# A change to a kernel

A Trainium2 kernel in raw Bass. Each change is traced through the code before it is run; then its result is given, and at the end why.

## The inputs

From the reference program:

~~~python
D_MODEL = 1024
BATCH = 1
SEQ = 2048
DEPTH = 1
DEC_BATCH = 1
DEC_SEQ = 32
PAST_LEN = 512
CHUNK = 64
PAST_CHUNKS = 8
ATT_WINDOW = PAST_CHUNKS * CHUNK
BAND = ATT_WINDOW + CHUNK
MIX_W = D_MODEL
ATT_W = MIX_W // 2
CONV_W = MIX_W - ATT_W
HEAD_DIM = 64
N_HEADS = ATT_W // HEAD_DIM
REL_CLIP = 128
N_REL = 2 * REL_CLIP + 1
CONV_WIDTH = 31
CONV_HIST = CONV_WIDTH - 1
D_FF = -(-8 * D_MODEL // (3 * 256)) * 256
PLE_DIM = 256
IN_COLS = 3 * ATT_W + 2 * CONV_W
EPS = 1e-6
NEG = -1e30
kernel_name = 'hybrid_chunk_attn_conformer_conv_step'
_drawn_inputs = setup_inputs
def setup_inputs(seed: int = 0) -> dict:
    key = jax.random.key(seed)
    ks = jax.random.split(key, 23)
    rows = min(ATT_WINDOW, PAST_LEN)
    def nrm(k, shape, scale):
        return jax.random.normal(k, shape, jnp.float32) * scale
    return {
        'x_prompt': nrm(ks[0], (BATCH, SEQ, D_MODEL), 1.0),
        'x_sample': nrm(ks[1], (DEC_BATCH, DEC_SEQ, D_MODEL), 1.0),
        'p_prompt': nrm(ks[2], (DEPTH, BATCH, SEQ, PLE_DIM), 1.0),
        'p_sample': nrm(ks[3], (DEPTH, DEC_BATCH, DEC_SEQ, PLE_DIM), 1.0),
        'cache_k': nrm(ks[4], (DEPTH, DEC_BATCH, rows, N_HEADS, HEAD_DIM), 1.0),
        'cache_v': nrm(ks[5], (DEPTH, DEC_BATCH, rows, N_HEADS, HEAD_DIM), 0.5),
        'state_conv': nrm(ks[6], (DEPTH, DEC_BATCH, CONV_HIST, CONV_W), 0.5),
        'g_mix': 1.0 + nrm(ks[7], (DEPTH, D_MODEL), 0.02),
        'w_in': nrm(ks[8], (DEPTH, D_MODEL, IN_COLS), D_MODEL ** -0.5),
        'q_gain': 1.0 + nrm(ks[9], (DEPTH, HEAD_DIM), 0.02),
        'k_gain': 1.0 + nrm(ks[10], (DEPTH, HEAD_DIM), 0.02),
        'rel_bias': nrm(ks[11], (DEPTH, N_HEADS, N_REL), 0.1),
        'conv_w': nrm(ks[12], (DEPTH, CONV_WIDTH, CONV_W), CONV_WIDTH ** -0.5),
        'conv_b': nrm(ks[13], (DEPTH, CONV_W), 0.01),
        'conv_ln_g': 1.0 + nrm(ks[14], (DEPTH, CONV_W), 0.02),
        'conv_ln_b': nrm(ks[15], (DEPTH, CONV_W), 0.01),
        'w_out': nrm(ks[16], (DEPTH, MIX_W, D_MODEL), MIX_W ** -0.5),
        'g_ffn': 1.0 + nrm(ks[17], (DEPTH, D_MODEL), 0.02),
        'w_gate_up': nrm(ks[18], (DEPTH, D_MODEL, 2 * D_FF), D_MODEL ** -0.5),
        'w_down': nrm(ks[19], (DEPTH, D_FF, D_MODEL), D_FF ** -0.5),
        'g_ple': 1.0 + nrm(ks[20], (DEPTH, D_MODEL), 0.02),
        'w_ple_gate': nrm(ks[21], (DEPTH, D_MODEL, D_MODEL), D_MODEL ** -0.5),
        'w_ple_proj': nrm(ks[22], (DEPTH, PLE_DIM, D_MODEL), PLE_DIM ** -0.5),
    }
def setup_inputs(seed=0):
    import zlib
    import numpy as np
    out = dict(_drawn_inputs(seed))
    spreads = {}
    factors = {'q_gain': 31.469,
     'rel_bias': 8.0,
     'conv_b': 7.398,
     'conv_ln_g': 6.148,
     'conv_ln_b': 25.997,
     'g_ffn': 4.444,
     'g_ple': 64.0}
    for name, (base, spread) in spreads.items():
        noise = np.random.default_rng([zlib.crc32(name.encode()), seed]).standard_normal(out[name].shape)
        drawn = base * np.exp(spread * noise) if base else spread * noise
        out[name] = __import__('jax').numpy.asarray(drawn.astype(out[name].dtype))
    for name, factor in factors.items():
        out[name] = (out[name] * factor).astype(out[name].dtype)
    return out
~~~

## The kernel

This version passes the check below. Parts that the changes do not touch are left out, as marked.

~~~python
from contextlib import ExitStack
import concourse.bass as bass
from concourse import mybir
F32 = mybir.dt.float32
F32R = mybir.dt.float32r
ACT = mybir.ActivationFunctionType
ALU = mybir.AluOpType
AX = mybir.AxisListType
P = 128
D = 1024
SEQ, DEC = 2048, 32
NT = SEQ + DEC
NB = 5
N = NT // NB
KD = D // P
AW = 512
CT = AW // P
HEADS, HD = 8, 64
CHUNK, PAST = 64, 512
# ... lines 20 to 26 left out
TG = 104
NG = N // TG
# ... lines 29 to 31 left out
CW = 32
NCH = N // CW
BW = 5 * P
EXT = 767
def build(nc, t):
    with ExitStack() as ctx:
        def sb(name, shape, dt=F32, until=None):
            return (until or ctx).enter_context(nc.sbuf_tensor(name, shape, dt))
        def dram(name, shape, dt):
            return nc.dram_tensor(name, shape, dt, kind="Internal").ap()
        c = {
            "vec": sb("vec", [P, NVEC]), "ones": sb("ones", [P, P]), "ident": sb("ident", [P, P]),
            "eps": sb("eps", [P, 1]), "gq8": sb("gq8", [P, 1]),
            "gw": sb("gw", [P, CT, NCH, HIST + CW]),
# ... lines 46 to 54 stand in the diff
        with ExitStack() as middle:
            c["bias"] = sb("bias", [P, HEADS, BW], until=middle)
# ... lines 57 to 63 left out
def gw_load(sp, t, gw, w, ch, arrived):
    rows = t["o_g"].rearrange("(c p) n -> p c n", p=P)
    at = w * N + ch * CW if ch < NCH - 1 else w * N + ((w >> 2) * HIST + ch * CW)
# ... lines 67 to 101 left out
    mm = None
# ... lines 103 to 112 left out
        self.lo = ctx.enter_context(nc.sbuf_tensor(f"{tag}w_lo", [P, 2, kmax, P], F32R))
# ... lines 114 to 117 left out
    def load(self, sp, src, slot, kts):
        sp.dma_start(self.raw[:, slot, 0:kts, :].rearrange("p k c -> p (k c)"), src).then_inc(self.loaded[slot], 16)
    def high(self, act, v, pair, slot, kts):
        act.wait_ge(self.loaded[slot], pair * 16 + 16)
        act.wait_ge(self.used, v + 1)
        self.nc.scalar.activation(self.hi[:, slot, 0:kts, :], self.raw[:, slot, 0:kts, :],
                                  ACT.Copy).then_inc(self.hi_done, 1)
    def low(self, pool, v, slot, kts):
        pool.wait_ge(self.hi_done, v + 1)
        self.nc.gpsimd.tensor_tensor(self.lo[:, slot, 0:kts, :], self.raw[:, slot, 0:kts, :],
                                     self.hi[:, slot, 0:kts, :].bitcast(F32), ALU.subtract).then_inc(self.lo_done, 1)
def wrapped(b):
    return (b + 1) % NB
def project(nc, t, c, s):
    NU = 20
    QK, VU, GU = 8, 8, 12
    FIN = 10
    with ExitStack() as ctx:
        def sb(name, shape, dt=F32):
            return ctx.enter_context(nc.sbuf_tensor("a_" + name, shape, dt))
        def ps(name, shape):
            return ctx.enter_context(nc.psum_tensor("a_" + name, shape, F32))
        def sem(name):
            return ctx.enter_context(nc.semaphore("a_" + name))
# ... lines 142 to 153 left out
        zn = sb("zn", [P, 2, N])
# ... lines 155 to 161 stand in the diff
        room = c["gw"][:, :, :, :].rearrange("p c a b -> p (c a b)")
        cr, crh, crl = room[:, 0:CQ], room[:, CQ:2 * CQ].bitcast(F32R), room[:, 2 * CQ:3 * CQ].bitcast(F32R)
        zero = sb("zero", [P, CT, HIST])
        acc = ps("acc", [P, 2, 512])
        ps_rs = ps("ps_rs", [P, 512])
        ps_ss = ps("ps_ss", [P, 512])
        ps_bc = ps("ps_bc", [P, 2, 512])
        ps_vt = ps("ps_vt", [P, 2, 512])
# ... lines 170 to 175 left out
        v_tr, v_out, vh_out, vl_out = sem("v_tr"), sem("v_out"), sem("vh_out"), sem("vl_out")
        sig_out, glu_out = sem("sig_out"), sem("glu_out")
        st_qk = [sem("st_q"), sem("st_k")]
        st_v = sem("st_v")
# ... lines 180 to 191 left out
        def _(sp):
# ... lines 193 to 201 left out
            sp.dma_start(c["bias"][:, :, :], bass.AP(ext.tensor, P - 1, [[EXT - 1, P], [P * EXT, HEADS], [1, BW]])).then_inc(c["bias_in"], 16)
            sp.dma_start(t["o_ck"], t["ck_rows"]).then_inc(passed, 16)
            sp.dma_start(t["o_cv"], t["cv_rows"]).then_inc(passed, 16)
# ... lines 205 to 214 stand in the diff
                    if i == 2:
                        sp.wait_ge(x_hi, b * KD + KD)
                        sp.wait_ge(x_lo, b * KD + KD)
                        sp.dma_start(x[:, :, :].rearrange("p k n -> p (k n)"),
                                     t["x"][bass.ds(wrapped(b) * P, P), :]).then_inc(x_in, 16)
# ... lines 220 to 224 left out
                    if i == 9:
                        sp.wait_ge(cr_lo, b + 2)
                        for dst, src in ((s["ch"], crh), (s["cl"], crl)):
                            sp.dma_start(dst[:, bass.ds((b % 4) * CQ, CQ)], src.bitcast(F32)).then_inc(st_cr, 16)
                    if FIN <= i < FIN + QK:
                        j = i - FIN
# ... lines 231 to 244 stand in the diff
                        m = (i - GU) // 2
                        sp.wait_ge(glu_out, b * CT + (m + 2))
                        rows, cut = slice(m * P, (m + 1) * P), N - DEC
                        sp.dma_start(t["o_g"][rows, bass.ds(b * N + HIST, cut)],
                                     glu[:, m % 2, 0:cut]).then_inc(st_glu[m % 2], 16)
                        sp.dma_start(t["o_g"][rows, bass.ds(b * N + (b >> 2) * HIST + (HIST + cut), DEC)],
# ... lines 251 to 263 stand in the diff
                act.wait_ge(x_in, n_in)
                nc.scalar.activation(xsq[:, :, :], x[:, :, :], ACT.Square).then_inc(x_sq, 1)
            def split_x(k):
                nc.scalar.activation(uh[:, k, :], x[:, k, :], ACT.Identity,
                                     scale=vec[:, V_GMIX + k:V_GMIX + k + 1]).then_inc(x_hi, 1)
            def sqrt_rs(n):
                act.wait_ge(rs_mm, n)
                nc.scalar.activation(sd[:, :], ps_rs[:, 0:N], ACT.Sqrt, scale=1.0 / D,
                                     bias=c["eps"][:, :]).then_inc(rs_sd, 1)
# ... lines 273 to 281 left out
            with act.Fori(0, NB) as b:
                for i in range(NU):
# ... lines 284 to 305 left out
                    if i == QK:
                        act.wait_ge(ss_mm, b * QK + QK)
                        nc.scalar.activation(sd16[:, :], ps_ss[0:16, 0:N], ACT.Sqrt, scale=1.0 / HD,
                                             bias=c["eps"][0:16, :]).then_inc(ss_sd, 1)
                        sqrt_rs(b + 2)
                    if i == QK + 1:
                        act.wait_ge(ss_r, b + 1)
                        nc.scalar.activation(r16h[:, :], r16[:, :], ACT.Copy).then_inc(r_hi, 1)
# ... lines 314 to 323 stand in the diff
                        act.wait_ge(zn_out, b * QK + (j + 1))
                        nc.scalar.activation(znh[:, q, :], zn[:, q, :], ACT.Copy).then_inc(znh_out, 1)
# ... lines 326 to 338 left out
        def _(dve):
# ... lines 340 to 359 left out
            with dve.Fori(0, NB) as b:
                for i in range(NU):
# ... lines 362 to 380 left out
                    if i == QK + 1:
                        dve.wait_ge(r_hi, b + 1)
                        nc.vector.tensor_tensor(r16l[:, :], r16[:, :], r16h[:, :].bitcast(F32), ALU.subtract).then_inc(r_lo, 1)
                    if i == 7:
                        dve.wait_ge(cr_hi, b + 1)
                        nc.vector.tensor_tensor(crl, cr, crh.bitcast(F32), ALU.subtract).then_inc(cr_lo, 1)
                    if i == QK:
                        dve.wait_ge(ss_sd, b + 1)
# ... lines 389 to 406 stand in the diff
                        dve.wait_ge(znh_out, b * QK + (j + 1))
                        nc.vector.tensor_tensor(znl[:, q, :], zn[:, q, :], znh[:, q, :].bitcast(F32),
                                                ALU.subtract).then_inc(znl_out, 1)
# ... lines 410 to 417 left out
        def _(pe):
# ... lines 419 to 423 left out
            with pe.Fori(0, NB) as b:
                for i in range(NU):
# ... lines 426 to 450 left out
                    if VU < i <= VU + CT:
# ... lines 452 to 455 left out
                        for g in range(NG):
                            tr = nc.tensor.transpose(ps_vt[0:TG, m % 2, g * P:(g + 1) * P],
                                                     z[:, (i - 1) % 2, g * TG:(g + 1) * TG], c["ident"][:, :])
                        tr.then_inc(v_tr, 1)
                    if FIN <= i < FIN + QK:
# ... lines 461 to 465 left out
                        nc.tensor.matmul(ps_bc[:, j % 2, 0:N], selT[:, j, :], r16l[:, :], start=False,
# ... lines 467 to 474 stand in the diff
        def ps(name, shape):
            return ctx.enter_context(nc.psum_tensor("b_" + name, shape, F32))
# ... lines 477 to 525 stand in the diff
            whole = [(a, P, 0, 2 * PQ) for a in range(lo1, 5)]
            return whole + [(a, P, 0, PQ) for a in range(lo, lo1)] + [(5, P, PQ, PQ)]
        def parts(u):
# ... lines 529 to 604 stand in the diff
            pool.wait_ge(gw_in, 16 * NCH)
            n = 0
            for ct in range(CT):
                yc = y[:, ct, :].rearrange("p (a b) -> p a b", b=CW)
                w0 = V_CW + ct * TAPS
                nc.gpsimd.tensor_scalar(yc, gw[:, ct, :, 0:CW], vec[:, w0:w0 + 1],
                                        vec[:, V_CB + ct:V_CB + ct + 1], ALU.mult, ALU.add).then_inc(cv_step, 1)
            for k in range(1, TAPS):
                for ct in range(CT):
# ... lines 614 to 617 left out
                    nc.gpsimd.tensor_scalar(tc, gw[:, ct, :, k:k + CW], vec[:, wk:wk + 1], 0.0,
                                            ALU.mult, ALU.add).then_inc(cv_step, 1)
                    pool.wait_ge(cv_step, CT + 2 * n + 1)
                    nc.gpsimd.tensor_tensor(yc, yc, tc, ALU.add).then_inc(cv_step, 1)
                    n += 1
        @block.vector
        def _(dve):
# ... lines 625 to 790 stand in the diff
    GU = [OU, OU + HU]
    DU = [g + 2 * HF for g in GU]
    E0 = OU + 2 * HU
    NU = E0 + KD
# ... lines 795 to 797 left out
    with ExitStack() as ctx:
        def sb(name, shape, dt=F32):
            return ctx.enter_context(nc.sbuf_tensor("c_" + name, shape, dt))
        def ps(name, shape):
            return ctx.enter_context(nc.psum_tensor("c_" + name, shape, F32))
        def sem(name):
            return ctx.enter_context(nc.semaphore("c_" + name))
        ring = WeightRing(nc, ctx, "c_", HF)
        h = sb("h", [P, KD, N])
        mh, ml = (sb(n, [P, KD, N], F32R) for n in ("mh", "ml"))
        uh, ul = (sb(n, [P, KD, N], F32R) for n in ("uh", "ul"))
        hh, hl = (sb(n, [P, HF, N], F32R) for n in ("hh", "hl"))
# ... lines 810 to 828 left out
        stored = [sem("stored0"), sem("stored1")]
# ... lines 830 to 854 left out
        def phases(eng, b, step, fstep, cut=0, peel=0, first=0):
# ... lines 856 to 1219 left out
    part = [wi[AW * i:AW * (i + 1)] for i in range(5)]
# ... lines 1221 to 1256 left out
    heads = (1, 1, PAST, HEADS, HD)
# ... lines 1258 to 1261 left out
~~~

## The check

Each version is built for the chip and then run in the instruction-level simulator with its race detector on. The run must end, and the outputs must be finite and agree with the reference within bounds. A version can fail by a data race, a semaphore race, a deadlock, NaN or inf, wrong values, a read of memory that it has not written, or a refusal by the build. The simulator fills memory that was never written with NaN and refuses most reads of bytes that still belong to an earlier tile.

## Change 1, to the kernel above

~~~diff
--- before.py
+++ after.py
@@ -46,9 +46,9 @@
             "y": sb("y", [P, CT, N]),
         }
         s = {
-            "qh": dram("qh_d", (AW, NT), F32), "ql": dram("ql_d", (AW, NT), F32),
+            "q2": dram("q2_d", (HEADS * P, NT), F32),
             "kh": dram("kh_d", (AW, NT), F32), "kl": dram("kl_d", (AW, NT), F32),
-            "vh": dram("vh_d", (NT, AW), F32), "vl": dram("vl_d", (NT, AW), F32),
+            "v2": dram("v2_d", (NT, HEADS * P), F32),
             "mh": dram("mh_d", (AW, NT), F32), "ml": dram("ml_d", (AW, NT), F32),
             "ch": dram("ch_d", (P, 2 * CT * PAST), F32), "cl": dram("cl_d", (P, 2 * CT * PAST), F32),
         }
@@ -155,7 +155,7 @@
         znh, znl = sb("znh", [P, 2, N], F32R), sb("znl", [P, 2, N], F32R)
         z = sb("z", [P, 2, N])
         vt = sb("vt", [TG, NG, AW])
-        vh, vl = sb("vh", [TG, NG, AW], F32R), sb("vl", [TG, NG, AW], F32R)
+        v2 = sb("v2", [TG, NG, HEADS, 2, HD], F32R)
         sig = sb("sig", [P, N])
         glu = sb("glu", [P, 2, N])
         CQ = CT * PAST // 2
@@ -205,10 +205,10 @@
             sp.dma_start(t["o_g"][:, HIST + SEQ:HIST + SEQ + HIST], t["state"]).then_inc(passed, 16)
             sp.wait_ge(zeroed, 1)
             sp.dma_start(t["o_g"].rearrange("(c p) n -> p c n", p=P)[:, :, 0:HIST], zero[:, :, :]).then_inc(passed, 16)
-            sp.sem_inc(st_v, 48)
+            sp.sem_inc(st_v, 32)
             sp.sem_inc(st_cr, 32)
             for q in range(2):
-                sp.sem_inc(st_qk[q], (32, 48)[q])
+                sp.sem_inc(st_qk[q], (64, 48)[q])
                 sp.sem_inc(st_glu[q], 32)
             with sp.Fori(0, NB) as b:
                 for i in range(NU):
@@ -231,14 +231,20 @@
                         m, q = j // 2, j % 2
                         rows = slice(m * P, (m + 1) * P)
                         sp.wait_ge(znl_out, b * QK + (j + 1))
-                        sp.dma_start(s["qk"[q] + "h"][rows, bass.ds(b * N, N)], znh[:, q, :].bitcast(F32)).then_inc(st_qk[q], 16)
-                        sp.dma_start(s["qk"[q] + "l"][rows, bass.ds(b * N, N)], znl[:, q, :].bitcast(F32)).then_inc(st_qk[q], 16)
+                        if q == 0:
+                            for hh in range(2):
+                                for part, src in ((0, znh), (HD, znl)):
+                                    r0 = (2 * m + hh) * P + part
+                                    sp.dma_start(s["q2"][r0:r0 + HD, bass.ds(b * N, N)],
+                                                 src[hh * HD:(hh + 1) * HD, q, :].bitcast(F32)).then_inc(st_qk[q], 16)
                         if q:
+                            sp.dma_start(s["kh"][rows, bass.ds(b * N, N)], znh[:, q, :].bitcast(F32)).then_inc(st_qk[q], 16)
+                            sp.dma_start(s["kl"][rows, bass.ds(b * N, N)], znl[:, q, :].bitcast(F32)).then_inc(st_qk[q], 16)
                             sp.dma_start(t["o_k"][rows, bass.ds(b * N, N)], zn[:, q, :]).then_inc(st_qk[q], 16)
                     if i == VU + CT:
                         sp.wait_ge(vl_out, b * CT + CT)
-                        for dst, src in ((t["o_v"], vt[:, :, :]), (s["vh"], vh[:, :, :].bitcast(F32)),
-                                         (s["vl"], vl[:, :, :].bitcast(F32))):
+                        for dst, src in ((t["o_v"], vt[:, :, :]),
+                                         (s["v2"], v2[:, :, :, :, :].rearrange("p g h x d -> p g (h x d)").bitcast(F32))):
                             sp.dma_start(dst[bass.ds(b * N, N), :].rearrange("(g p) d -> p g d", p=TG),
                                          src).then_inc(st_v, 16)
                     if i > GU and i % 2:
@@ -251,13 +257,13 @@
                                      glu[:, m % 2, cut:N]).then_inc(st_glu[m % 2], 16)
             for q in range(2):
                 sp.wait_ge(ring.loaded[q], 16 * (NU * NB // 2 + 2))
-                sp.wait_ge(st_qk[q], (32, 48)[q] * (1 + NB * CT))
+                sp.wait_ge(st_qk[q], (64, 48)[q] * (1 + NB * CT))
                 sp.wait_ge(st_glu[q], 32 * (1 + 2 * NB))
             sp.wait_ge(x_in, 16 * NB)
             sp.wait_ge(cr_in, 16 * NB)
             sp.wait_ge(st_cr, 32 * (NB + 1))
             sp.wait_ge(passed, 16 * 4)
-            sp.wait_ge(st_v, 48 * (NB + 1))
+            sp.wait_ge(st_v, 32 * (NB + 1))
         @block.scalar
         def _(act):
             def square_x(n_in):
@@ -314,10 +320,9 @@
                     if VU < i <= VU + CT:
                         m = i - 1 - VU
                         act.wait_ge(v_tr, b * CT + (m + 1))
-                        act.wait_ge(st_v, b * 48 + 48)
-                        nc.scalar.activation(vh[:, :, m * P:(m + 1) * P],
-                                             ps_vt[0:TG, m % 2, :].rearrange("p (g d) -> p g d", g=NG),
-                                             ACT.Copy).then_inc(vh_out, 1)
+                        act.wait_ge(st_v, b * 32 + 32)
+                        tr = ps_vt[0:TG, m % 2, :].rearrange("p (g h d) -> p g h d", g=NG, h=2)
+                        nc.scalar.activation(v2[:, :, 2 * m:2 * m + 2, 0, :], tr, ACT.Copy).then_inc(vh_out, 1)
                     if FIN <= i < FIN + QK:
                         j = i - FIN
                         q = j % 2
@@ -389,18 +394,18 @@
                         nc.vector.reciprocal(r16[:, :], sd16[:, :]).then_inc(ss_r, 1)
                     if VU < i <= VU + CT:
                         m = i - 1 - VU
-                        cols = slice(m * P, (m + 1) * P)
                         tr = ps_vt[0:TG, m % 2, :].rearrange("p (g d) -> p g d", g=NG)
+                        heads = slice(2 * m, 2 * m + 2)
                         dve.wait_ge(vh_out, b * CT + (m + 1))
-                        nc.vector.tensor_copy(vt[:, :, cols], tr).then_inc(v_out, 1)
-                        nc.vector.tensor_tensor(vl[:, :, cols], tr, vh[:, :, cols].bitcast(F32),
-                                                ALU.subtract).then_inc(vl_out, 1)
+                        nc.vector.tensor_copy(vt[:, :, m * P:(m + 1) * P], tr).then_inc(v_out, 1)
+                        nc.vector.tensor_tensor(v2[:, :, heads, 1, :], tr.rearrange("p g (h d) -> p g h d", h=2),
+                                                v2[:, :, heads, 0, :].bitcast(F32), ALU.subtract).then_inc(vl_out, 1)
                     if FIN <= i < FIN + QK:
                         j = i - FIN
                         q = j % 2
                         gain = vec[:, V_GK:V_GK + 1] if q else c["gq8"][:, :]
                         dve.wait_ge(bc_mm, b * QK + (j + 1))
-                        dve.wait_ge(st_qk[q], (b * CT + (j // 2 + 1)) * (32, 48)[q])
+                        dve.wait_ge(st_qk[q], (b * CT + (j // 2 + 1)) * (64, 48)[q])
                         nc.vector.scalar_tensor_tensor(zn[:, q, :], zqk[:, j, :], gain, ps_bc[:, q, 0:N],
                                                        ALU.mult, ALU.mult).then_inc(zn_out, 1)
                         dve.wait_ge(zn_out, b * QK + (j + 1))
@@ -467,8 +472,8 @@
                                          stop=True).then_inc(bc_mm, 1)
 def attend(nc, t, c, s):
     PQ, GT, WIN, PW = P, 6, 6 * P, BW
-    UG = 2 * HEADS
-    HP = HEADS // 2
+    NS, NR = 5, 6
+    NI = 9 * HEADS
     with ExitStack() as ctx:
         def sb(name, shape, dt=F32):
             return ctx.enter_context(nc.sbuf_tensor("b_" + name, shape, dt))
@@ -477,49 +482,46 @@
         def sem(name):
             return ctx.enter_context(nc.semaphore("b_" + name))
         bias, bias_in = c["bias"], c["bias_in"]
-        qh, ql = (sb(n, [P, HP, 2 * PQ], F32R) for n in ("qh", "ql"))
-        kh, kl = (sb(n, [P, 2, HP, WIN], F32R) for n in ("kh", "kl"))
-        vh, vl = (sb(n, [P, 2, GT, AW], F32R) for n in ("vh", "vl"))
+        q2 = sb("q2", [P, NS, 2 * PQ], F32R)
+        kh2, kl2 = (sb(n, [P, NS, WIN], F32R) for n in ("kh2", "kl2"))
+        v2 = sb("v2", [P, NS, GT, P], F32R)
         pr = sb("pr", [P, 3, PW])
-        nmx, rsum, rinv = sb("nmx", [P, 3]), sb("rsum", [P, 3]), sb("rinv", [P, 3])
-        pth, ptl = (sb(n, [P, 2, GT, 2, 2 * PQ], F32R) for n in ("pth", "ptl"))
-        ath, atl = (sb(n, [P, 2, 2 * PQ], F32R) for n in ("ath", "atl"))
+        nmx, rsum, rinv = sb("nmx", [P, 3]), sb("rsum", [P, 3]), sb("rinv", [P, NR, HD])
+        pth, ptl = (sb(n, [P, 2, GT, 2 * PQ], F32R) for n in ("pth", "ptl"))
+        vlow, osum, att = (sb(n, [HD, 2, 2 * PQ]) for n in ("vlow", "osum", "att"))
+        ath, atl = (sb(n, [HD, 2, 2 * PQ], F32R) for n in ("ath", "atl"))
         tmp = sb("tmp", [P, N])
         ps_s = ps("ps_s", [P, 2, 2, 512])
         ps_t = ps("ps_t", [P, 2, 512])
-        ps_o = ps("ps_o", [P, 2, 2, 2 * PQ])
+        ps_o = ps("ps_o", [P, 2, 512])
         masked, gw_in = sem("masked"), sem("gw_in")
-        win_in = [sem("win_in0"), sem("win_in1")]
-        q_in = [sem(f"q_in{hp}") for hp in range(HP)]
-        sc_turn, q_turn = sem("sc_turn"), sem("q_turn")
-        qk_done, sc_done, ex_done, rinv_done, pn_done, tr_done = (sem(n) for n in (
-            "qk_done", "sc_done", "ex_done", "rinv_done", "pn_done", "tr_done"))
-        pth_done, ptl_done, pv_done, ath_done, atl_done = (sem(n) for n in (
-            "pth_done", "ptl_done", "pv_done", "ath_done", "atl_done"))
+        item_in = [sem(f"item_in{k}") for k in range(NS)]
+        qk_done, sc_done, ex_done, rinv_done, tr_done = (sem(n) for n in (
+            "qk_done", "sc_done", "ex_done", "rinv_done", "tr_done"))
+        pth_done, ptl_done, pv_done = sem("pth_done"), sem("ptl_done"), sem("pv_done")
+        vlow_done, osum_done, att_done, ath_done, atl_done = (sem(n) for n in (
+            "vlow_done", "osum_done", "att_done", "ath_done", "atl_done"))
         stored = [sem("stored0"), sem("stored1")]
         cv_step = sem("cv_step")
-        def pair(j, first):
-            return {"q0": j * PQ, "j": j, "mq": PQ, "tile0": first, "keys": [P] * (j + 5 - first),
-                    "bias0": (first - j) * P}
-        FIRST = [{"g": g, "slot": g % 2, "pairs": [pair(j, 4 - 2 * g) for j in range(2)]} for g in range(2)]
-        SAMPLE = {"g": 8, "slot": 0,
-                  "pairs": [{"q0": 0, "j": 0, "mq": DEC, "tile0": 0, "keys": [P] * 4 + [DEC], "bias0": 0}]}
-        def inner(it):
-            return [{"g": it * 2 + (2 + k), "slot": k, "pairs": [pair(j, j) for j in range(2)]} for k in range(2)]
-        def sections(eng, run):
-            run(FIRST, 0, 0, 0)
-            with eng.Fori(0, 3) as it:
-                run(inner(it), it * (2 * UG) + 2 * UG, it * (2 * HP) + 2 * HP, it * 2 + 2)
-            run([SAMPLE], 8 * UG, 8 * HP, 8)
-        def units(groups):
-            return [{**p, "slot": g["slot"], "hp": hp, "hh": hh, "g": g["g"], "group": k, "w": sum(p["keys"]),
-                     "quad": k * HP + hp}
-                    for k, g in enumerate(groups) for hp in range(HP) for p in g["pairs"] for hh in range(2)]
-        def out_at(us, i):
-            per = 4 if us[0]["mq"] == P else 2
-            return i // per - 1 + 1 if i % per == per - 1 and i // per >= 1 else 0
-        def products(g):
-            ps_ = g["pairs"]
+        def item(n):
+            g, h = divmod(n, HEADS)
+            if g == 8:
+                return {"n": n, "g": g, "h": h, "first": 0, "wd": DEC,
+                        "pairs": [{"j": 0, "mq": DEC, "tile0": 0, "keys": [P] * 4 + [DEC], "bias0": 0}]}
+            first = max(0, 4 - 2 * g)
+            pairs = []
+            for j in range(2):
+                lo = max(first, j)
+                pairs.append({"j": j, "mq": PQ, "tile0": lo, "keys": [P] * (j + 5 - lo), "bias0": (lo - j) * P})
+            return {"n": n, "g": g, "h": h, "first": first, "wd": 2 * PQ, "pairs": pairs}
+        items = [item(n) for n in range(NI)]
+        us = [{**p, "n": it["n"], "h": it["h"], "q0": p["j"] * PQ, "w": sum(p["keys"]),
+               "last": p is it["pairs"][-1]} for it in items for p in it["pairs"]]
+        NU = len(us)
+        unit0 = [min(i for i, u in enumerate(us) if u["n"] == n) for n in range(NI)]
+        per = [len(it["pairs"]) for it in items]
+        def products(it):
+            ps_ = it["pairs"]
             if len(ps_) == 1:
                 return [(k, wd, 0, DEC) for k, wd in enumerate(ps_[0]["keys"])]
             lo, lo1 = ps_[0]["tile0"], ps_[1]["tile0"]
@@ -529,76 +531,68 @@
             n = len(u["keys"])
             return [(0, range(min(n, 3)), 1 if n > 3 else 2)] + ([(1, range(3, n), 1)] if n > 3 else [])
         def pieces(u, part, tiles):
-            mq, q0 = u["mq"], u["q0"]
+            mq, q0, sl = u["mq"], u["q0"], u["n"] % 2
             full, a = sum(u["keys"][k] == P for k in tiles), u["tile0"] + tiles[0]
             flat = ps_t[:, part, 0:full * P].rearrange("p (t q) -> p t q", q=P)[:, :, 0:mq]
-            out = [(flat, lambda tl: tl[:, u["quad"] % 2, a:a + full, u["hh"], q0:q0 + mq])]
+            out = [(flat, lambda tl: tl[:, sl, a:a + full, q0:q0 + mq])]
             if full < len(tiles):
                 k = u["keys"][-1]
                 out.append((ps_t[0:k, part, full * P:full * P + mq],
-                            lambda tl: tl[0:k, u["quad"] % 2, a + full, u["hh"], q0:q0 + mq]))
+                            lambda tl: tl[0:k, sl, a + full, q0:q0 + mq]))
             return out
-        def rows(d):
-            return d.rearrange("(c p) n -> p c n", p=P)
         block = ctx.enter_context(nc.Block())
         @block.sync
         def _(sp):
-            def load_window(g):
-                sl, at = g["slot"], g["g"]
-                short = (2 - at) * 2 * PQ if isinstance(at, int) and at < 2 else 0
-                k0 = at * (2 * PQ) - (PAST - short)
-                for dst, src in ((kh, "kh"), (kl, "kl")):
-                    sp.dma_start(dst[:, sl, :, short:WIN].bitcast(F32),
-                                 rows(s[src])[:, :, bass.ds(k0, WIN - short)]).then_inc(win_in[sl], 16)
-                for dst, src in ((vh, "vh"), (vl, "vl")):
-                    sp.dma_start(dst[:, sl, short // P:GT, :].bitcast(F32),
-                                 s[src][bass.ds(k0, WIN - short), :].rearrange("(t p) d -> p t d", p=P)).then_inc(win_in[sl], 16)
-            def load_q(n, c0, width):
-                for hp in range(HP):
-                    if not (isinstance(n, int) and n == 0):
-                        sp.wait_ge(qk_done, n * UG + 4 * (hp + 1) - UG)
-                        sp.sem_inc(q_turn, 1)
-                    for dst, src in ((qh, "qh"), (ql, "ql")):
-                        sp.dma_start(dst[:, hp, 0:width].bitcast(F32),
-                                     s[src][hp * P:(hp + 1) * P, bass.ds(c0, width)]).then_inc(q_in[hp], 16)
-            def store_group(n, c0, width):
-                for hp in range(HP):
-                    sp.wait_ge(atl_done, n * HP + (hp + 1))
-                    for dst, src in ((s["mh"], ath), (s["ml"], atl)):
-                        sp.dma_start(dst[hp * P:(hp + 1) * P, c0], src[:, hp % 2, 0:width].bitcast(F32)).then_inc(stored[hp % 2], 16)
-            G = 2 * PQ
-            load_q(0, 0, G)
-            load_window(FIRST[0])
-            load_window(FIRST[1])
+            def load(n):
+                it = items[n]
+                g, h, sl, got = it["g"], it["h"], n % NS, item_in[n % NS]
+                c0 = min(g, 8) * 2 * PQ
+                sp.dma_start(q2[:, sl, 0:it["wd"]].bitcast(F32),
+                             s["q2"][h * P:(h + 1) * P, c0:c0 + it["wd"]]).then_inc(got, 16)
+                hd = slice(h * HD, (h + 1) * HD)
+                if g < 8:
+                    short = it["first"] * P
+                    k0 = c0 - PAST + short
+                    for half in range(2):
+                        rows = slice(half * HD, (half + 1) * HD)
+                        for dst, src in ((kh2, s["kh"]), (kl2, s["kl"])):
+                            sp.dma_start(dst[rows, sl, short:WIN].bitcast(F32),
+                                         src[hd, k0:k0 + WIN - short]).then_inc(got, 16)
+                    sp.dma_start(v2[:, sl, it["first"]:GT, :].bitcast(F32),
+                                 s["v2"][k0:k0 + WIN - short, h * P:(h + 1) * P].rearrange(
+                                     "(t p) d -> p t d", p=P)).then_inc(got, 16)
+                else:
+                    hp, hh = divmod(h, 2)
+                    old = slice(hh * HD, (hh + 1) * HD)
+                    for half in range(2):
+                        rows = slice(half * HD, (half + 1) * HD)
+                        for dst, src, cache in ((kh2, s["kh"], s["ch"]), (kl2, s["kl"], s["cl"])):
+                            sp.dma_start(dst[rows, sl, PAST:PAST + DEC].bitcast(F32),
+                                         src[hd, SEQ:NT]).then_inc(got, 16)
+                            sp.dma_start(dst[rows, sl, 0:PAST].bitcast(F32),
+                                         cache[old, hp * PAST:(hp + 1) * PAST]).then_inc(got, 16)
+                    sp.dma_start(v2[0:DEC, sl, 4, :].bitcast(F32), s["v2"][SEQ:NT, h * P:(h + 1) * P]).then_inc(got, 16)
+                    for part, cache in ((0, s["ch"]), (1, s["cl"])):
+                        sp.dma_start(v2[:, sl, 0:4, part * HD:(part + 1) * HD].bitcast(F32),
+                                     cache[:, CT * PAST:].rearrange("p (c n) -> p c n", c=CT)[:, :, hd]).then_inc(got, 16)
+            def store(n):
+                it = items[n]
+                c0 = it["g"] * 2 * PQ
+                sp.wait_ge(atl_done, n + 1)
+                for dst, src in ((s["mh"], ath), (s["ml"], atl)):
+                    sp.dma_start(dst[it["h"] * HD:(it["h"] + 1) * HD, c0:c0 + it["wd"]],
+                                 src[:, n % 2, 0:it["wd"]].bitcast(F32)).then_inc(stored[n % 2], 16)
+            for n in range(NS):
+                load(n)
             for ch in range(NCH):
                 gw_load(sp, t, c["gw"], 0, ch, gw_in)
+            for n in range(NI):
+                if n + NS < NI:
+                    sp.wait_ge(pv_done, n + 1)
+                    load(n + NS)
+                store(n)
             for q in range(2):
-                sp.sem_inc(stored[q], 32)
-            def group(n, last):
-                load_q(n + 1, SEQ if last else (n + 1) * G, DEC if last else G)
-                store_group(n, bass.ds(n * G, G), G)
-                sp.wait_ge(pv_done, n * HP + HP)
-            for k in range(2):
-                group(k, False)
-                load_window({"g": 2 + k, "slot": k})
-            with sp.Fori(0, 2) as it:
-                for k in range(2):
-                    group(it * 2 + (2 + k), False)
-                    load_window({"g": it * 2 + (4 + k), "slot": k})
-            group(6, False)
-            new = bass.ds(SEQ, DEC)
-            for dst, name in ((kh, "kh"), (kl, "kl")):
-                sp.dma_start(dst[:, 0, :, PAST:PAST + DEC].bitcast(F32), rows(s[name])[:, :, new]).then_inc(win_in[0], 16)
-                sp.dma_start(dst[:, 0, :, 0:PAST].bitcast(F32),
-                             s["c" + name[1]][:, 0:CT * PAST].rearrange("p (c n) -> p c n", c=HP)).then_inc(win_in[0], 16)
-            for dst, name in ((vh, "vh"), (vl, "vl")):
-                sp.dma_start(dst[0:DEC, 0, 4, :].bitcast(F32), s[name][new, :]).then_inc(win_in[0], 16)
-                sp.dma_start(dst[:, 0, 0:4, :].bitcast(F32),
-                             s["c" + name[1]][:, CT * PAST:].rearrange("p (c n) -> p c n", c=HP)).then_inc(win_in[0], 16)
-            group(7, True)
-            store_group(8, bass.ds(SEQ, DEC), DEC)
-            for q in range(2):
-                sp.wait_ge(stored[q], 32 * (1 + 9 * HP // 2))
+                sp.wait_ge(stored[q], 32 * (NI // 2))
         @block.gpsimd
         def _(pool):
             y, gw, vec = c["y"], c["gw"], c["vec"]
@@ -625,166 +619,180 @@
             dve.wait_ge(bias_in, 16)
             nc.vector.memset(bias[0:CHUNK, :, PW - CHUNK:PW], NEG).then_inc(masked, 1)
             nc.vector.memset(bias[CHUNK:P, :, 0:CHUNK], NEG).then_inc(masked, 1)
-            def run(groups, n0, k0, g0):
-                us = units(groups)
-                last_of = {u["quad"]: i for i, u in enumerate(us)}
-                def scores(i):
-                    u = us[i]
-                    mq, h, half = u["mq"], 2 * u["hp"] + u["hh"], u["w"] // 2
-                    dve.wait_ge(masked, 2)
-                    dve.wait_ge(qk_done, n0 + (i + 1))
-                    if i >= 3:
-                        dve.wait_ge(tr_done, n0 * 2 + 2 * (i - 2))
-                    dve.sem_inc(sc_turn, 1)
-                    nc.vector.tensor_tensor_reduce(
-                        out=pr[0:mq, i % 3, 0:2 * half].rearrange("p (a b) -> p a b", a=2),
-                        in0=ps_s[0:mq, i % 2, :, 0:half],
-                        in1=bias[0:mq, h, u["bias0"]:u["bias0"] + 2 * half].rearrange("p (a b) -> p a b", a=2),
-                        scale=-1.0, scalar=3e38, op0=ALU.add, op1=ALU.min,
-                        accum_out=nmx[0:mq, i % 3:i % 3 + 1]).then_inc(sc_done, 1)
-                def normalise(i):
-                    u = us[i]
-                    mq, w, q = u["mq"], u["w"], i % 3
-                    dve.wait_ge(ex_done, n0 + (i + 1))
-                    if i >= 3:
-                        dve.wait_ge(pn_done, n0 + (i - 2))
-                    nc.vector.reciprocal(rinv[0:mq, q:q + 1], rsum[0:mq, q:q + 1]).then_inc(rinv_done, 1)
-                    dve.wait_ge(rinv_done, n0 + (i + 1))
-                    nc.vector.tensor_scalar(pr[0:mq, q, 0:w], pr[0:mq, q, 0:w], rinv[0:mq, q:q + 1], None,
-                                            ALU.mult).then_inc(pn_done, 1)
-                def low(i, which):
-                    for part, tiles, steps in parts(us[i]):
-                        if part == which:
-                            dve.wait_ge(pth_done, n0 * 2 + (2 * i + part + 1))
-                            for src, dst in pieces(us[i], part, tiles):
-                                last = nc.vector.tensor_tensor(dst(ptl), src, dst(pth).bitcast(F32), ALU.subtract)
-                            last.then_inc(ptl_done, steps)
-                def out_low(k):
-                    u = us[last_of[k]]
-                    wd = 2 * PQ if u["mq"] == P else DEC
-                    dve.wait_ge(ath_done, k0 + (k + 1))
-                    for hh in range(2):
-                        part = slice(HD * hh, HD * hh + HD)
-                        last = nc.vector.tensor_tensor(atl[part, k % 2, 0:wd], ps_o[part, k % 2, hh, 0:wd],
-                                                       ath[part, k % 2, 0:wd].bitcast(F32), ALU.subtract)
-                    last.then_inc(atl_done, 1)
-                for i in range(3):
-                    scores(i)
-                normalise(0)
-                for i in range(len(us)):
-                    low(i, 0)
-                    if i + 1 < len(us):
-                        normalise(i + 1)
-                    low(i, 1)
-                    if i + 3 < len(us):
-                        scores(i + 3)
-                    if out_at(us, i):
-                        out_low(out_at(us, i) - 1)
-                out_low(us[-1]["quad"])
-            sections(dve, run)
+            def scores(i):
+                u = us[i]
+                mq, h, half = u["mq"], u["h"], u["w"] // 2
+                dve.wait_ge(masked, 2)
+                dve.wait_ge(qk_done, i + 1)
+                if i >= 3:
+                    dve.wait_ge(tr_done, 2 * (i - 2))
+                nc.vector.tensor_tensor_reduce(
+                    out=pr[0:mq, i % 3, 0:2 * half].rearrange("p (a b) -> p a b", a=2),
+                    in0=ps_s[0:mq, i % 2, :, 0:half],
+                    in1=bias[0:mq, h, u["bias0"]:u["bias0"] + 2 * half].rearrange("p (a b) -> p a b", a=2),
+                    scale=-1.0, scalar=3e38, op0=ALU.add, op1=ALU.min,
+                    accum_out=nmx[0:mq, i % 3:i % 3 + 1]).then_inc(sc_done, 1)
+            def inverse(i):
+                u = us[i]
+                mq = u["mq"]
+                dve.wait_ge(ex_done, i + 1)
+                if i >= NR:
+                    dve.wait_ge(pv_done, us[i - NR]["n"] + 1)
+                nc.vector.reciprocal(rinv[0:mq, i % NR, :],
+                                     rsum[0:mq, i % 3:i % 3 + 1].broadcast_to([mq, HD])).then_inc(rinv_done, 1)
+            def low(i, which):
+                for part, tiles, steps in parts(us[i]):
+                    if part == which:
+                        dve.wait_ge(pth_done, 2 * i + part + 1)
+                        for src, dst in pieces(us[i], part, tiles):
+                            last = nc.vector.tensor_tensor(dst(ptl), src, dst(pth).bitcast(F32), ALU.subtract)
+                        last.then_inc(ptl_done, steps)
+            def out_sum(n):
+                wd, q = items[n]["wd"], n % 2
+                dve.wait_ge(vlow_done, n + 1)
+                nc.vector.tensor_tensor(osum[:, q, 0:wd], ps_o[0:HD, q, 0:wd], vlow[:, q, 0:wd], ALU.add).then_inc(osum_done, 1)
+            def out_scale(n):
+                wd, q = items[n]["wd"], n % 2
+                dve.wait_ge(osum_done, n + 1)
+                nc.vector.tensor_tensor(att[:, q, 0:wd], osum[:, q, 0:wd], ps_o[0:HD, q, 2 * PQ:2 * PQ + wd],
+                                        ALU.mult).then_inc(att_done, 1)
+            def out_low(n):
+                wd, q = items[n]["wd"], n % 2
+                dve.wait_ge(ath_done, n + 1)
+                nc.vector.tensor_tensor(atl[:, q, 0:wd], att[:, q, 0:wd], ath[:, q, 0:wd].bitcast(F32),
+                                        ALU.subtract).then_inc(atl_done, 1)
+            for i in range(2):
+                scores(i)
+            scores(2)
+            inverse(0)
+            for i in range(NU):
+                n = us[i]["n"]
+                low(i, 0)
+                if i + 1 < NU:
+                    inverse(i + 1)
+                low(i, 1)
+                if i + 3 < NU:
+                    scores(i + 3)
+                if i == unit0[n] and n >= 2:
+                    out_sum(n - 2)
+                    out_scale(n - 2)
+                if us[i]["last"] and n >= 2:
+                    out_low(n - 2)
+            for n in (NI - 2, NI - 1):
+                out_sum(n)
+                out_scale(n)
+                out_low(n)
         @block.scalar
         def _(act):
-            def run(groups, n0, k0, g0):
-                us = units(groups)
-                last_of = {u["quad"]: i for i, u in enumerate(us)}
-                def exp(i):
-                    u = us[i]
-                    mq, w, q = u["mq"], u["w"], i % 3
-                    act.wait_ge(sc_done, n0 + (i + 1))
-                    nc.scalar.activation(pr[0:mq, q, 0:w], pr[0:mq, q, 0:w], ACT.Exp, scale=-1.0,
-                                         bias=nmx[0:mq, q:q + 1], accum_out=rsum[0:mq, q:q + 1]).then_inc(ex_done, 1)
-                def high(i):
-                    u = us[i]
-                    if u["quad"] >= 2:
-                        act.wait_ge(pv_done, k0 + (u["quad"] - 1))
-                    for part, tiles, steps in parts(u):
-                        act.wait_ge(tr_done, n0 * 2 + (2 * i + part + 1))
-                        for src, dst in pieces(u, part, tiles):
-                            last = nc.scalar.activation(dst(pth), src, ACT.Copy)
-                        last.then_inc(pth_done, steps)
-                def out_high(k):
-                    u = us[last_of[k]]
-                    wd = 2 * PQ if u["mq"] == P else DEC
-                    act.wait_ge(pv_done, k0 + (k + 1))
-                    act.wait_ge(stored[k % 2], g0 * 64 + 32 * (k // 2 + 1))
-                    for hh in range(2):
-                        part = slice(HD * hh, HD * hh + HD)
-                        last = nc.scalar.activation(ath[part, k % 2, 0:wd], ps_o[part, k % 2, hh, 0:wd], ACT.Copy)
-                    last.then_inc(ath_done, 1)
-                for i in range(2):
-                    exp(i)
-                for i in range(len(us)):
-                    high(i)
-                    if i + 2 < len(us):
-                        exp(i + 2)
-                    if out_at(us, i):
-                        out_high(out_at(us, i) - 1)
-                out_high(us[-1]["quad"])
-            sections(act, run)
+            def exp(i):
+                u = us[i]
+                mq, w, q = u["mq"], u["w"], i % 3
+                act.wait_ge(sc_done, i + 1)
+                if i >= 3:
+                    act.wait_ge(rinv_done, i - 2)
+                nc.scalar.activation(pr[0:mq, q, 0:w], pr[0:mq, q, 0:w], ACT.Exp, scale=-1.0,
+                                     bias=nmx[0:mq, q:q + 1], accum_out=rsum[0:mq, q:q + 1]).then_inc(ex_done, 1)
+            def high(i):
+                u = us[i]
+                if u["n"] >= 2:
+                    act.wait_ge(pv_done, u["n"] - 1)
+                for part, tiles, steps in parts(u):
+                    act.wait_ge(tr_done, 2 * i + part + 1)
+                    for src, dst in pieces(u, part, tiles):
+                        last = nc.scalar.activation(dst(pth), src, ACT.Copy)
+                    last.then_inc(pth_done, steps)
+            def out_part(n):
+                wd, q = items[n]["wd"], n % 2
+                act.wait_ge(pv_done, n + 1)
+                if n >= 2:
+                    act.wait_ge(osum_done, n - 1)
+                nc.scalar.activation(vlow[:, q, 0:wd], ps_o[HD:P, q, 0:wd], ACT.Copy).then_inc(vlow_done, 1)
+            def out_high(n):
+                wd, q = items[n]["wd"], n % 2
+                act.wait_ge(att_done, n + 1)
+                if n >= 2:
+                    act.wait_ge(stored[q], 32 * (n // 2))
+                nc.scalar.activation(ath[:, q, 0:wd], att[:, q, 0:wd], ACT.Copy).then_inc(ath_done, 1)
+            for i in range(2):
+                exp(i)
+            for i in range(NU):
+                n = us[i]["n"]
+                high(i)
+                if i + 2 < NU:
+                    exp(i + 2)
+                if i == unit0[n] and n >= 2:
+                    out_part(n - 2)
+                if us[i]["last"] and n >= 2:
+                    out_high(n - 2)
+            for n in (NI - 2, NI - 1):
+                out_part(n)
+                out_high(n)
         @block.tensor
         def _(pe):
-            def run(groups, n0, k0, g0):
-                us = units(groups)
-                per = len(us) // (HP * len(groups))
-                def scores(i):
-                    u = us[i]
-                    part, ct = slice(HD * u["hh"], HD * u["hh"] + HD), u["hp"]
-                    mq, sl, q0, at = u["mq"], u["slot"], u["q0"], u["tile0"] * P
-                    if i == 0 or us[i - 1]["group"] != u["group"]:
-                        got = 64 * 4 + 16 * 8 if mq != P else u["g"] * 32 + (64 - 32 * sl)
-                        pe.wait_ge(win_in[sl], got)
-                    if u["hh"] == 0 and u["j"] == 0:
-                        pe.wait_ge(q_in[ct], u["g"] * 32 + 32)
-                    if i >= 2:
-                        pe.wait_ge(sc_done, n0 + (i - 1))
-                    half = u["w"] // 2
-                    for a in range(2):
-                        keys = slice(at + a * half, at + (a + 1) * half)
-                        for j, (qt, kt) in enumerate(((qh, kh), (qh, kl), (ql, kh))):
-                            mm = nc.tensor.matmul(ps_s[0:mq, i % 2, a, 0:half], qt[part, ct, q0:q0 + mq],
-                                                  kt[part, sl, ct, keys], start=j == 0, stop=j == 2)
-                    mm.then_inc(qk_done, 1)
-                def transposes(i):
-                    u = us[i]
-                    mq = u["mq"]
-                    pe.wait_ge(pn_done, n0 + (i + 1))
-                    for part, tiles, steps in parts(u):
-                        if i >= 1:
-                            pe.wait_ge(ptl_done, n0 * 2 + (2 * i + part - 1))
-                        for at, k in enumerate(tiles):
-                            wd = u["keys"][k]
-                            mm = nc.tensor.transpose(ps_t[0:wd, part, at * P:at * P + mq],
-                                                     pr[0:mq, i % 3, k * P:k * P + wd], c["ident"][0:mq, 0:mq])
-                        mm.then_inc(tr_done, steps)
-                def values(k, part):
-                    u = us[k * per]
-                    todo = products(groups[u["group"]])
-                    n = len(todo)
-                    if part == 0:
-                        pe.wait_ge(ptl_done, n0 * 2 + 2 * per * (k + 1))
-                        if k >= 2:
-                            pe.wait_ge(atl_done, k0 + (k - 1))
-                    mm = None
-                    for x in range(n * part // per, n * (part + 1) // per):
-                        a, wd, q0, nq = todo[x]
-                        for j, (pt, vt) in enumerate(((pth, vh), (ptl, vh), (pth, vl))):
-                            mm = nc.tensor.matmul(ps_o[:, k % 2, :, q0:q0 + nq],
-                                                  vt[0:wd, u["slot"], a, u["hp"] * P:(u["hp"] + 1) * P],
-                                                  pt[0:wd, k % 2, a, :, q0:q0 + nq],
-                                                  start=x == 0 and j == 0, stop=x == n - 1 and j == 2)
-                    if part == per - 1:
-                        mm.then_inc(pv_done, 1)
-                for i in range(3):
-                    scores(i)
-                for i in range(len(us)):
-                    transposes(i)
-                    if i + 3 < len(us):
-                        scores(i + 3)
-                    if i >= per:
-                        values(i // per - 1, i % per)
-                for part in range(per):
-                    values(us[-1]["quad"], part)
-            sections(pe, run)
+            def scores(i):
+                u = us[i]
+                mq, sl, q0, at = u["mq"], u["n"] % NS, u["q0"], u["tile0"] * P
+                if i == unit0[u["n"]]:
+                    n = u["n"]
+                    full = sum(1 for k in range(sl, n + 1, NS) if k < 8 * HEADS)
+                    pe.wait_ge(item_in[sl], 96 * full + 192 * (n // NS + 1 - full))
+                if i >= 2:
+                    pe.wait_ge(sc_done, i - 1)
+                half = u["w"] // 2
+                for a in range(2):
+                    keys = slice(at + a * half, at + (a + 1) * half)
+                    nc.tensor.matmul(ps_s[0:mq, i % 2, a, 0:half], q2[:, sl, q0:q0 + mq], kh2[:, sl, keys],
+                                     start=True, stop=False)
+                    mm = nc.tensor.matmul(ps_s[0:mq, i % 2, a, 0:half], q2[:, sl, q0:q0 + mq], kl2[:, sl, keys],
+                                          start=False, stop=True)
+                mm.then_inc(qk_done, 1)
+            def transposes(i):
+                u = us[i]
+                mq = u["mq"]
+                pe.wait_ge(ex_done, i + 1)
+                for part, tiles, steps in parts(u):
+                    if i >= 1:
+                        pe.wait_ge(ptl_done, 2 * i + part - 1)
+                    for at, k in enumerate(tiles):
+                        wd = u["keys"][k]
+                        mm = nc.tensor.transpose(ps_t[0:wd, part, at * P:at * P + mq],
+                                                 pr[0:mq, i % 3, k * P:k * P + wd], c["ident"][0:mq, 0:mq])
+                    mm.then_inc(tr_done, steps)
+            def values(n, part):
+                it = items[n]
+                todo = products(it)
+                count, q, sl = len(todo), n % 2, n % NS
+                if part == 0:
+                    pe.wait_ge(rinv_done, unit0[n] + per[n])
+                    if n >= 2:
+                        pe.wait_ge(att_done, n - 1)
+                    for p in it["pairs"]:
+                        mq = p["mq"]
+                        nc.tensor.transpose(ps_o[0:HD, q, 2 * PQ + p["j"] * PQ:2 * PQ + p["j"] * PQ + mq],
+                                            rinv[0:mq, (unit0[n] + p["j"]) % NR, :], c["ident"][0:mq, 0:mq])
+                    pe.wait_ge(ptl_done, 2 * (unit0[n] + per[n]))
+                for x in range(count * part // per[n], count * (part + 1) // per[n]):
+                    a, wd, q0, nq = todo[x]
+                    for j, pt in enumerate((pth, ptl)):
+                        mm = nc.tensor.matmul(ps_o[:, q, q0:q0 + nq], v2[0:wd, sl, a, :], pt[0:wd, q, a, q0:q0 + nq],
+                                              start=x == 0 and j == 0, stop=x == count - 1 and j == 1)
+                if part == per[n] - 1:
+                    mm.then_inc(pv_done, 1)
+            for i in range(3):
+                scores(i)
+            for i in range(NU):
+                n = us[i]["n"]
+                transposes(i)
+                if i + 3 < NU:
+                    scores(i + 3)
+                if n:
+                    if per[n] == per[n - 1]:
+                        values(n - 1, us[i]["j"])
+                    else:
+                        for part in range(per[n - 1]):
+                            values(n - 1, part)
+            for part in range(per[NI - 1]):
+                values(NI - 1, part)
 def finish(nc, t, c, s):
     OU, HF = 8, KF // 2
     HU = 2 * HF + KD
~~~

### Trace

1. The diff, hunk by hunk.
 - `build`: DRAM `q2` [1024, NT] replaces `qh`/`ql`, and `v2` [NT, 1024] replaces `vh`/`vl`.
 - `project`: SBUF `v2` [104,4,8,2,64]; `st_v` step 48 to 32; `st_qk[0]` step 32 to 64; q and v stores; ACT and DVE writes of V.
 - `attend` declarations: per-item slots `q2`, `kh2`, `kl2`, `v2` (5 slots), `rinv` [P,6,64], new `vlow`, `osum`, `att`; `ps_o` [P,2,512]; new semaphores; items and units unrolled.
 - `attend` SP: `load`, `store`, main loop.
 - `attend` DVE, ACT and PE: normalisation moves to the output; two matmuls per product.

2. Counts in `project`. An even j issues 2×2 DMAs of 16, which is 64. The preload is 64, DVE waits `(b*CT + (j//2+1))*64`, and the end waits 64·(1+20). At b=0, m=0 the wait is 64, met by the preload; at m=1 it is 128, so the four stores of m=0 have landed. V: `o_v` and `v2` make 32; ACT waits 32 at b=0 and the last wait is 32·6. These agree.

3. Layout of the q store. `r0 = (2m+hh)*P + part` takes 64 rows from `src[hh*HD:...]`, so head h holds qh in rows 0–63 and ql in 64–127 of its block; m=3, hh=1 ends at row 1024. SP waits `znl_out`, which follows `znh_out`. All bytes are written by the final waits, before `attend` loads them.

4. V writes. ACT writes `v2[:, :, 2m:2m+2, 0, :]`, shape [104,4,2,64], from 512 PSUM columns viewed as g=4, h=2, d=64. DVE waits `vh_out`, then writes part 1, reading part 0 and one PSUM operand. Each operand has at most three free dimensions, and the Trainium skill's vector-state page names three 3-D patterns for tensor_tensor. The next ACT trip touches heads 2m+2 and up: disjoint bytes. The flattened DMA row of 1024 is head, part, d, matching `h*P:(h+1)*P` as [vh|vl].

5. Space and names. Project: 2×8192 becomes 16384 bytes. Attend: K 49152 to 30720, V 49152 to 15360, pth/ptl 49152 to 24576, q 8192 to 5120; `vlow`, `osum`, `att` add 6144 and `rinv` about 1.5 KiB. It shrinks. PSUM stays 4+2+2 = 8 banks. Semaphores fall in number.

6. Loads. g=0: first=4, short=512, k0=0, 256 keys. g=1: first=2, k0=0, 512 keys. g=2: k0=0, 768 keys. Six DMAs make 96. g=8: 1+8+1+2 = 12, making 192. PE's `96*full + 192*(...)` for n=64 (slot 4): k=4,9,...,59 gives 12 full and one sample, 1152+192. It matches. Could two loads share the count? `load(n+5)` follows `pv_done >= n+1`, which PE posts after its wait for item n, so no.

7. Are unloaded tiles read? g=0 j=0: `tile0`=4, one key tile, columns 512–639; j=1: 512–767. Products are (4,P,0,256) and (5,P,128,128), `v2` tiles 4 and 5 only. g≥2: whole tiles 1–4, tile 0 for the first half, 5 for the second. Sample: keys 0–543, tile 4 rows 0–31. Cache K columns `hp*PAST`, rows `hh*64`; V tiles 0–3 with `hd` columns. All are loaded.

8. Arithmetic. q2ᵀ·kh2 gives (qh+ql)·kh and kl2 adds (qh+ql)·kl. The V product puts vh·p on partitions 0–63 and vl·p on 64–127; `osum` adds them. `rinv` [mq,64] transposed gives 1/sum in every row per query, multiplied in `att`. Softmax still subtracts the row maximum.

9. Does the first value matmul destroy the transposed inverse in the same bank? Transposes write columns 256–511 of bank q, then x=0 starts on columns 0–255. The Trainium skill's PSUM page says a first matmul clears bits, not data, and unwritten bytes remain readable. For g<8 the first product spans all 256 columns, so later ones accumulate correctly. The passing `ps_vt` loop likewise packs four transposes in one bank. The inverse survives.

10. Bank q reuse. PE waits `att_done >= n-1`, meaning item n-2's scale has finished; that follows `osum_done` and `vlow_done`, so both readers of the bank are past. Meanwhile bank q^1 is the one read. ACT reads partitions 64–127 before DVE reads 0–63, under `vlow_done`. No collision remains.

11. Buffers in SBUF. `pr[i%3]`: scores waits `tr_done 2(i-2)`. `rsum`: exp(3) waits `rinv_done` 1, inverse(0). `rinv`: inverse(6) waits pv of item 0. pth/ptl: high of item n waits pv of n-2. `vlow`: `osum_done n-1`. `ath`: stored 32·(n//2), e.g. n=2 needs 32. `att`: out_low(n-2) precedes out_sum(n) and out_scale(n) on DVE, the latter waiting `osum_done`; ACT's read was confirmed by `ath_done`. `osum`: out_sum(n) waits for vlow n, which sits behind att n-2. These close.

12. Deadlock? inverse(i+1) in DVE trip i needs pv of unit i-5's item, done by PE step i-2, whose scores(i+1) needs only score i-1. scores(i+3) at i=128 needs load(67): pv of item 62 (PE steps 126–127) and store of 61 (DVE trip 127). In the single-unit tail, i=129 needs load(68): pv of 63, run at step 128, and store 62, from DVE trip 128. ACT out_high(n-2) waits for DVE's scale in the same trip, after high and exp are issued, so DVE is not held. At the switch, n=64 runs both parts of item 63. The end runs items 70 and 71 on all engines. No cycle.

13. Legality. `rsum[...].broadcast_to([mq, HD])` is a repeated source; the ACT copy moves partitions 64–127 to 0–63, both starting on quadrants; GpSimd touches no PSUM here. DVE operands have at most one PSUM input each. Whether the builder objects to the broadcast is not printed.

14. Weighing: no count, slot or order was found wrong. The riskiest access is DVE's read of the inverse in `ps_o[0:HD, q, 2*PQ:...]` after an accumulation started in that bank; it is closed by the transposes being issued first and by starts leaving data intact. Forecast: the version passes.

Verdict before the run: it passes the check (chance of passing: 83 in 100).

### Result

The version passed the check. It also gave the right result on a Trainium2 chip.

## Why change 1 passed

A near version deadlocked:

~~~text
DeadlockException: Deadlock detected!
simulate(): machine quiescent with 5 timeline(s) still parked — deadlock:
  Core 0: SP waits for PE, PE waits for SP.
  The program has branches, so an instruction said to be still to come may never run.
  Core 0: SP is stuck at I-1983 (DMACopy, kernel.py:550): b_pv_done (Sem171) is 0 and must be >= 1. PE I-6632 (Matmult, kernel.py:777) would add 1, but comes 6 instructions after I-6626, where PE is stuck; 71 more instructions would add to it.
[cut]
~~~

From that version to this one:

~~~diff
--- before.py
+++ after.py
@@ -473,5 +473,5 @@
 def attend(nc, t, c, s):
     PQ, GT, WIN, PW = P, 6, 6 * P, BW
-    NS, NR = 3, 6
+    NS, NR = 5, 6
     NI = 9 * HEADS
     with ExitStack() as ctx:
~~~

The easiest place to break was the loop between SP and PE over the item slots. SP runs `sp.wait_ge(pv_done, n + 1)` before `load(n + NS)`. PE issues `scores(i + 3)` ahead of `values(n - 1, ...)` in the same trip, and its queue blocks at the `item_in[sl]` wait.

With `NS` = 3, `load(3)` waits for `pv_done` 1. PE trip 3 issues `scores(6)`, the first unit of item 3, before `values(0, 1)`, which posts that 1. Each waits for the other. The near version's message fits: SP's DMACopy needs `b_pv_done` >= 1 and finds 0, and I-6632 is 6 instructions past I-6626, where PE stands. That I-6626 belongs to `scores(6)` is likely; the message names no unit.

`NS, NR = 5, 6` opens the loop. Item 5 is first scored as unit 10 in trip 7, while `values(0, 1)` ran in trip 3. The tightest place is the switch to single units: trip 128 scores unit 131, item 67, before `values` for item 63. `load(67)` needs `pv_done` only up to item 62, finished in trip 127; SP's `store(61)` ahead of it ends on DVE trip 127. By the same count a depth of 4 would block one trip earlier: trip 127 scores unit 130, item 66, before `values(62, 1)`, and `load(66)` would then need item 62 (not run).

The rule, slot depth against issue lead, comes from the code.

The trace in hindsight. Step 12 decided it, with trips 128 and 129 recounted correctly, though it did not try the first reload.

Two phrases in step 12 are false. "whose scores(i+1) needs only score i-1": where that unit opens an item, it also waits on `item_in[sl]`, the very wait that blocks with three slots. "The end runs items 70 and 71 on all engines": PE's closing loop runs item 71 alone, and item 70's values run in the last trip; only DVE and ACT finish both.

The result settles the doubt in step 13 about the broadcast operand of the reciprocal, and step 9's claim that the transposed inverse survives the accumulation start, in the simulator and in the reported chip run.

To carry over. When loads into a ring of slots wait for the last consumer, and the consuming engine issues later scores before that consumer's closing work, compare slot depth with the lead at the first reload and where the units per item change.
